# A change to a kernel

A Trainium2 kernel in raw Bass. Each change is traced through the code before it is run; then its result is given, and at the end why.

## The inputs

From the reference program:

~~~python
D_MODEL = 1024
BATCH = 1
SEQ = 256
DEPTH = 2
BRANCH_W = 512
N_BRANCH = 3
CONV_K = 3
POOL_WINDOWS = (2, 4, 8, 16)
N_POOL_GROUPS = 4
POOL_GROUP_W = BRANCH_W // N_POOL_GROUPS
N_HEADS = 8
N_KV_HEADS = 2
HEAD_DIM = 64
KV_W = N_KV_HEADS * HEAD_DIM
WINDOW = 128
BLOCK = 128
ROPE_THETA = 10000.0
NEG_INF = -1e30
D_FF = 3584
N_EXPERTS = 8
TOP_K = 2
D_FF_EXPERT = 1792
PLE_DIM = 256
EPS = 1e-6
OFF_CONV_C = BRANCH_W
OFF_CONV_U = 2 * BRANCH_W
OFF_POOL = 3 * BRANCH_W
OFF_Q = OFF_POOL + BRANCH_W
OFF_K = OFF_Q + N_HEADS * HEAD_DIM
OFF_V = OFF_K + KV_W
OFF_GATE = OFF_V + KV_W
D_IN = OFF_GATE + N_BRANCH * D_MODEL
kernel_name = 'hybrid_conv_pool_swa_moe_trunk'
_drawn_inputs = setup_inputs
def setup_inputs(seed: int = 0) -> dict:
    key = jax.random.key(seed)
    ks = jax.random.split(key, 24)
    def nrm(k, shape, scale):
        return jax.random.normal(k, shape, jnp.float32) * scale
    def gain(k, shape):
        return 1.0 + 0.01 * jax.random.normal(k, shape, jnp.float32)
    n_dense = (DEPTH + 1) // 2
    n_moe = DEPTH // 2
    return {
        'x': nrm(ks[0], (BATCH, SEQ, D_MODEL), 1.0),
        'p': nrm(ks[1], (DEPTH, BATCH, SEQ, PLE_DIM), 1.0),
        'positions': jnp.broadcast_to(jnp.arange(SEQ, dtype=jnp.int32), (BATCH, SEQ)),
        'norm_mix_g': gain(ks[2], (DEPTH, D_MODEL)),
        'w_in': nrm(ks[3], (DEPTH, D_MODEL, D_IN), D_MODEL ** -0.5),
        'conv_w': nrm(ks[4], (DEPTH, CONV_K, BRANCH_W), CONV_K ** -0.5),
        'pool_w': nrm(ks[5], (DEPTH, N_POOL_GROUPS, POOL_GROUP_W, POOL_GROUP_W), POOL_GROUP_W ** -0.5),
        'pool_scale': 1.0 + 0.1 * jax.random.normal(ks[6], (DEPTH, BRANCH_W), jnp.float32),
        'attn_sinks': nrm(ks[7], (DEPTH, N_HEADS), 1.0),
        'w_branch': nrm(ks[8], (DEPTH, N_BRANCH, BRANCH_W, D_MODEL), BRANCH_W ** -0.5),
        'w_out': nrm(ks[9], (DEPTH, D_MODEL, D_MODEL), D_MODEL ** -0.5),
        'norm_ffn_g': gain(ks[10], (DEPTH, D_MODEL)),
        'ffn_w_gu': nrm(ks[11], (n_dense, D_MODEL, 2 * D_FF), D_MODEL ** -0.5),
        'ffn_w_down': nrm(ks[12], (n_dense, D_FF, D_MODEL), D_FF ** -0.5),
        'moe_router': nrm(ks[13], (n_moe, D_MODEL, N_EXPERTS), D_MODEL ** -0.5),
        'moe_w_gu': nrm(ks[14], (n_moe, N_EXPERTS, D_MODEL, 2 * D_FF_EXPERT), D_MODEL ** -0.5),
        'moe_w_down': nrm(ks[15], (n_moe, N_EXPERTS, D_FF_EXPERT, D_MODEL), D_FF_EXPERT ** -0.5),
        'norm_ple_g': gain(ks[16], (DEPTH, D_MODEL)),
        'ple_w_proj': nrm(ks[17], (DEPTH, PLE_DIM, D_MODEL), PLE_DIM ** -0.5),
        'ple_w_gate': nrm(ks[18], (DEPTH, D_MODEL, D_MODEL), D_MODEL ** -0.5),
        'final_norm_g': gain(ks[19], (D_MODEL,)),
    }
def setup_inputs(seed=0):
    import zlib
    import numpy as np
    out = dict(_drawn_inputs(seed))
    spreads = {}
    factors = {'norm_mix_g': 2.716,
     'attn_sinks': 19.205,
     'norm_ffn_g': 13.046,
     'norm_ple_g': 200.0,
     'final_norm_g': 182.558,
     'p': 3.937,
     'ple_w_proj': 3.944,
     'ple_w_gate': 5.795}
    for name, (base, spread) in spreads.items():
        noise = np.random.default_rng([zlib.crc32(name.encode()), seed]).standard_normal(out[name].shape)
        drawn = base * np.exp(spread * noise) if base else spread * noise
        out[name] = __import__('jax').numpy.asarray(drawn.astype(out[name].dtype))
    for name, factor in factors.items():
        out[name] = (out[name] * factor).astype(out[name].dtype)
    return out
~~~

## The kernel

This version passes the check below. Parts that the changes do not touch are left out, as marked.

~~~python
from contextlib import ExitStack
import numpy as np
import concourse.bass as bass
from concourse import mybir
F32 = mybir.dt.float32
F32R = mybir.dt.float32r
I32 = mybir.dt.int32
U32 = mybir.dt.uint32
ALU = mybir.AluOpType
ACT = mybir.ActivationFunctionType
AX = mybir.AxisListType
P = 128
D = 1024
SEQ = 256
NB = SEQ // P
KD = D // P
DEPTH = 2
BW = 512
CH = BW // P
HEADS, KV_HEADS, HD = 8, 2, 64
HALF = HD // 2
D_FF = 3584
EXPERTS = 8
D_FFE = 1792
PLE = 256
EPS = 1e-6
NEG = -1e30
OFF_POOL, OFF_Q, OFF_K, OFF_GATE = 1536, 2048, 2560, 2816
RAW, SPLIT = 7, 3
TILE = 2048
BODY_F = 7
BODY_TILES = 3 * BODY_F
MIX, ATT, ATT_OUT = 2, 1, 11
PROJ_BANKS = [(0, 2), (0, 4)]
SCATTER_BANKS = (2, 0)
T_CHAN = 3
T_GATE = T_CHAN + 8
T_OUT = T_GATE + 18
FFN_BODIES = [D_FF // (256 * BODY_F), EXPERTS]
T_FFN = [T_OUT + 4, T_OUT + 5]
T_PROJ = [T_FFN[0] + BODY_TILES * FFN_BODIES[0], T_OUT + 4]
T_PLE = [T_PROJ[0] + 1, T_FFN[1] + BODY_TILES * FFN_BODIES[1]]
LAYER_T0 = [0, T_PLE[0] + 4]
N_TILES = LAYER_T0[1] + T_PLE[1] + 4
def swiglu_blocks(moe, kind, f):
    if moe:
        return (0,) if kind == "" else ()
    if f:
        return (0, 1) if kind == "" else ()
    return {"a": (), "b": (0,), "": (1,)}[kind]
# ... lines 51 to 72 left out
def turn_order(n):
    if n % 4 == 1:
        return [(b, half) for half in range(2) for b in range(NB)]
    return [(b, half) for b in range(NB) for half in range(2)]
def turn_bank(blk, half):
    return (6, 4)[half] + blk
def trunk(nc, x, p, positions, norm_mix_g, w_in, conv_w, pool_w, pool_scale, attn_sinks, w_branch,
# ... lines 80 to 82 left out
    with ctx:
        def sb(name, shape, dt=F32):
            return ctx.enter_context(nc.sbuf_tensor(name, shape, dt))
        def sem(name):
            return ctx.enter_context(nc.semaphore(name))
        raw = sb("raw", [P, RAW, TILE])
        split = sb("split", [P, SPLIT, 2, TILE], F32R)
        X = sb("X", [P, NB, D])
        Y = sb("Y", [P, NB, D])
        M = sb("M", [P, NB, D])
        g_row = sb("g_row", [P, D])
        hT = sb("hT", [P, 2, KD, SEQ], F32R)
# ... lines 95 to 110 left out
        router_sb = sb("router_sb", [P, KD, EXPERTS])
# ... lines 112 to 145 left out
        G = sb("G", [P, NB, P], F32R)
        GT = sb("GT", [P, SEQ], F32R)
# ... lines 148 to 165 left out
        ps = ctx.enter_context(nc.psum_tensor("ps", [P, 8, 512], F32))
        landed = [sem(f"landed{i}") for i in range(RAW)]
        hi_ready, lo_ready, tile_used = sem("hi_ready"), sem("lo_ready"), sem("tile_used")
# ... lines 169 to 171 left out
        pos_in, small_in, g_in = sem("pos_in"), sem("small_in"), sem("g_in")
# ... lines 173 to 178 left out
        turned, hT_hi, hT_lo = sem("turned"), sem("hT_hi"), sem("hT_lo")
        p_turned, pT_hi, pT_lo = sem("p_turned"), sem("pT_hi"), sem("pT_lo")
# ... lines 181 to 184 left out
        conv_v, pool_step, rcount_ready = sem("conv_v"), sem("pool_step"), sem("rcount_ready")
# ... lines 186 to 220 left out
        STREAMS = {1: (landed, hi_ready, lo_ready, tile_used),
                   2: (landed2, hi_ready2, lo_ready2, tile_used2)}
        def slot(t, s, n):
            return split[:, t % SPLIT, s, :].rearrange("p (k n) -> p k n", n=n)
        def raw_slot(t, n):
            return raw[:, t % RAW, :].rearrange("p (k n) -> p k n", n=n)
        def wait_product(eng, b, last, signal, n, t, i=0, per=0, stream=1):
            if b == last:
                eng.wait_ge(STREAMS[stream][3], t + 1 + i * per)
            else:
                eng.wait_ge(signal, n)
        def wait_half(eng, b, nh, signal, n0, t, i=0, per=0):
            if (b, nh) == (NB - 1, 1):
                eng.wait_ge(tile_used, t + 1 + i * per)
            else:
                eng.wait_ge(signal, n0 + 2 * b + nh + 1)
        def cols(nh):
            return slice(nh * 512, (nh + 1) * 512)
        def scores_of(u):
            return sc[:, :] if u % 3 == 2 else tmp[:, u % 3 * 512:(u % 3 + 1) * 512]
        def halves(a):
            return a.rearrange("p (h n) -> p h n", h=2)
        def two_banks(b0):
            return ps[:, b0:b0 + 2, :]
        block = ctx.enter_context(nc.Block())
        @block.sync
        def _(sp):
            def fetch(t, parts, i=0, per=0, stream=1):
                land, _, lo, _ = STREAMS[stream]
                if t >= RAW:
                    sp.wait_ge(lo, t - RAW + 1 + i * per)
                for dst, src in parts:
                    sp.dma_start(dst, src).then_inc(land[t % RAW], 32 // len(parts))
            def rows(w, k0, nk, c0, n):
                return w[k0 * P:(k0 + nk) * P, c0:c0 + n].rearrange("(k p) n -> p k n", p=P)
# ... lines 256 to 273 left out
            def experts(stream, t0):
                with sp.Fori(0, EXPERTS) as e:
                    gu = moe_w_gu[0, bass.ds(e, 1)].rearrange("e k n -> (e k) n")
                    dn = moe_w_down[0, bass.ds(e, 1)].rearrange("e k n -> (e k) n")
                    ffn(stream, t0, gu, dn, D_FFE, 0, e)
            for b in range(NB):
                sp.dma_start(X[:, b, :], x[0, b * P:(b + 1) * P, :]).then_inc(x_in[b], 16)
            for l in range(DEPTH):
# ... lines 282 to 304 left out
                if l:
# ... lines 306 to 308 left out
                    with sp.If(more > 0):
                        sp.wait_ge(lo_ready, u)
                        for land in landed2:
                            sp.sem_inc(land, 32 * (BODY_TILES // RAW))
# ... lines 313 to 323 left out
        def on_all(row):
            return row.broadcast_to([P, row.shape[-1]])
        @block.gpsimd
        def _(pool):
# ... lines 328 to 347 left out
            pool.wait_ge(consts, 9)
            def layer_loads(l):
                if l:
                    pool.wait_ge(mixed_done, l)
                    pool.wait_ge(pool_lo, 2 * l)
                    pool.wait_ge(conv_lo, 2 * l)
                    pool.wait_ge(probs, 6 * l)
                pool.dma_start(poolw_sb[:, :, :], pool_w[l].rearrange("g c d -> c g d")).then_inc(small_in, 16)
                for k in range(3):
                    pool.dma_start(convw_sb[:, :, k], conv_w[l, k].rearrange("(c p) -> p c", p=P),
                                   allow_slow_non_contiguous=True
                                   ).then_inc(small_in, 16)
                pool.dma_start(pscale_sb[:, :], pool_scale[l].rearrange("(c p) -> p c", p=P),
                               allow_slow_non_contiguous=True
                               ).then_inc(small_in, 16)
                pool.dma_start(sinks_sb[:, :], on_all(attn_sinks[l:l + 1, :])).then_inc(small_in, 16)
            def rms(n):
                for b in range(NB):
                    pool.wait_ge(ms_ready, 2 * (NB * n + b + 1))
                    pool.tensor_scalar(rstd[:, b:b + 1], ms[:, b, 0:1], ms[:, b, 1:2], EPS, ALU.add, ALU.add
                                       ).then_inc(ms_plus, 1)
                    pool.wait_ge(ms_plus, NB * n + b + 1)
                    pool.tensor_tensor(rstd[:, b:b + 1], rstd[:, b:b + 1], power[:, :], ALU.pow
                                       ).then_inc(rstd_ready, 1)
                if n + 1 < len(gains):
                    pool.wait_ge(y_ready, 2 * NB * (n + 1))
                    pool.dma_start(g_row[:, :], on_all(gains[n + 1])).then_inc(g_in, 16)
            def pooling(l):
                step = CH * (CH + 1) // 2 + 2 * CH
                n = l * step
                def chain(ins, n):
                    ins.then_inc(pool_step, 1)
                    pool.wait_ge(pool_step, n)
                pool.wait_ge(conv_v, 2 * (l + 1))
                for g in range(CH):
                    pool.wait_ge(chan_out, 2 * l + g // 2 + 1)
                    if g:
                        pool.wait_ge(pooled_ready, CH * l + g)
                    src, w = upool[:, g, :], 1
                    for k in range(g + 1):
                        dst = wsum[:, k % 2, :]
                        n += 1
                        chain(pool.tensor_tensor(dst[:, 16:], src[:, 16:], src[:, 16 - w:16 - w + SEQ], ALU.add), n)
                        src, w = dst, 2 * w
                    n += 1
                    chain(pool.tensor_scalar(wsum[:, (g + 1) % 2, 16:], src[:, 16:], 1.0 / w, None, ALU.mult), n)
                    n += 1
                    mean = wsum[:, (g + 1) % 2, :]
                    chain(pool.tensor_tensor(mean[:, 16:15 + w], src[:, 16:15 + w], rcount[:, 0:w - 1],
                                             ALU.mult), n)
                    pool.tensor_tensor(pooled[:, g, :], mean[:, 16:], upool[:, g, 16:], ALU.subtract
                                       ).then_inc(pooled_ready, 1)
            layer_loads(0)
            pool.wait_ge(rcount_ready, 1)
            pool.dma_start(router_sb[:, :, :],
                           moe_router[0].rearrange("(k p) e -> p k e", p=P)).then_inc(small_in, 16)
            for l in range(DEPTH):
                for n in range(3):
                    if l and n == 2:
                        pool.wait_ge(logit_done, NB)
                        pool.memset(ye[:, :, :].bitcast(U32), 0).then_inc(ye_lo[1], 2)
                        pool.memset(GT[:, :].bitcast(U32), 0).then_inc(gT_ready[1], 1)
                    if n == 1:
                        pooling(l)
                    rms(3 * l + n)
                    if l == 0 and n == 1:
                        layer_loads(1)
                        pool.wait_ge(pooled_ready, CH)
                        pool.dma_start(p_sb, p[1, 0].rearrange("(b p) n -> p b n", p=P)).then_inc(p_in[1], 16)
            rms(6)
        @block.scalar
        def _(act):
            def split_hi(t, i=0, per=0, stream=1):
                land, hi, _, used = STREAMS[stream]
                visits = BODY_TILES // RAW if per else 0
                act.wait_ge(land[t % RAW], 32 * (t // RAW + 1) + i * (32 * visits))
                if t >= SPLIT:
                    act.wait_ge(used, t - SPLIT + 1 + i * per)
                act.activation(split[:, t % SPLIT, 0, :], raw[:, t % RAW, :], ACT.Copy).then_inc(hi, 1)
            def turn_hi(n, places=None):
                for at, (b, half) in enumerate(turn_order(n)):
                    if places is None or at in places:
                        act.wait_ge(turned, 4 * n + at + 1)
                        act.activation(hT[:, 0, 4 * half:4 * half + 4, b * P:(b + 1) * P],
                                       ps[:, turn_bank(b, half), :].rearrange("p (k n) -> p k n", k=4),
                                       ACT.Copy).then_inc(hT_hi, 1)
            def mean_square(b, nh, ready, count):
                act.wait_ge(ready, count)
                act.activation(Y[:, b, cols(nh)], X[:, b, cols(nh)], ACT.Square, scale=D ** -0.5,
                               accum_out=ms[:, b, nh:nh + 1]).then_inc(ms_ready, 1)
            def yn_hi_of(b):
                act.wait_ge(y_ready, 2 * (NB * 4 + b + 1))
                act.activation(yn[:, 0, b], Y[:, b, :], ACT.Copy).then_inc(yn_hi, 1)
            def proj_out_of(l, b):
                wait_half(act, b, 1, proj_done, 3 * l, LAYER_T0[l] + T_PROJ[l])
                act.activation(halves(M[:, b, :]), two_banks(PROJ_BANKS[l][b]), ACT.Copy
                               ).then_inc(proj_out, 1)
            def p_hi(l, bank):
                act.wait_ge(p_turned, l + 1)
                act.activation(pT[:, 0], ps[:, bank, :].rearrange("p (k n) -> p k n", k=2), ACT.Copy
                               ).then_inc(pT_hi, 1)
            def softmax_exp(l, u):
                nh, n = (4, P) if u < 2 else (2, SEQ)
                h0 = 4 * u if u < 2 else 2 * (u - 2)
                act.wait_ge(masked, 6 * l + u + 1)
                for h in range(nh):
                    s = scores_of(u)[:, h * n:(h + 1) * n]
                    act.activation(s, s, ACT.Exp, bias=nmx[:, u % 2, h:h + 1],
                                   accum_out=den[:, u % 2, h:h + 1])
                act.activation(esk[:, u % 2, 0:nh], esk[:, u % 2, 0:nh], ACT.Exp).then_inc(exped, 1)
            def body(s, nb, moe, t0, i, last_split):
# ... lines 459 to 461 left out
                for step, kind, f in body_schedule(moe):
# ... lines 463 to 480 left out
                    elif step == "gather":
                        gather_hi(s, 2 + i * 2)
                    elif step == "close" and moe:
                        act.wait_ge(STREAMS[stream][3], t0 + BODY_TILES + i * BODY_TILES)
                        act.wait_ge(ws_ready[s], 1 + i)
# ... lines 486 to 488 left out
            def gather_hi(s, n):
                for half in range(2):
                    act.wait_ge(gathered[s], n + half + 1)
                    act.activation(xe[:, 0, 4 * half:4 * half + 4, :],
                                   ps[:, 2 + half, :].rearrange("p (k n) -> p k n", k=4), ACT.Copy
                                   ).then_inc(xe_hi[s], 1)
            def experts(s, t0):
                gather_hi(s, 0)
                if s == 2:
                    act.wait_ge(tile_used, LAYER_T0[1] + T_PLE[1])
                    act.sem_inc(hi_ready2, BODY_TILES)
                    for t in range(2):
                        split_hi(BODY_TILES + t, stream=2)
                with act.Fori(0, EXPERTS - 1) as e:
                    body(s, 1, True, t0, e, 2)
                body(s, 1, True, t0, EXPERTS - 1, 0)
            act.dma_start(pos_i[:, :], positions[0].rearrange("(b p) -> p b", p=P),
                          allow_slow_non_contiguous=True).then_inc(pos_in, 16)
            act.dma_start(freq[:, :], on_all(inv_freq)).then_inc(pos_in, 16)
            act.dma_start(g_row[:, :], on_all(gains[0])).then_inc(g_first, 16)
            act.dma_start(p_sb, p[0, 0].rearrange("(b p) n -> p b n", p=P)).then_inc(p_in[0], 16)
            for b in range(NB):
                for nh in range(2):
                    mean_square(b, nh, x_in[b], 16)
            p_hi(0, 0)
            turn_hi(0)
            split_hi(0)
            act.wait_ge(rope_ang, 1)
            act.activation(sin2[:, :, 1, :], ang[:, 0], ACT.Sin).then_inc(rope_ready, 1)
            act.activation(sin2[:, :, 0, :], ang[:, 0], ACT.Sin, scale=-1.0).then_inc(rope_ready, 1)
            act.activation(cos1[:, :, :], ang[:, 1], ACT.Sin).then_inc(rope_ready, 1)
            split_hi(1)
            for l in range(DEPTH):
                t0 = LAYER_T0[l]
                for j in range(T_CHAN):
                    split_hi(t0 + j + 2)
                for b in range(NB):
                    wait_product(act, b, NB - 1, kv_done, l + 1, t0 + 2)
                    act.activation(v_sb[:, b, :], ps[:, b, P:2 * P], ACT.Copy).then_inc(v_ready, 1)
                for j in range(8):
                    split_hi(t0 + T_CHAN + j + 2)
                    if j < 2:
                        act.wait_ge(tile_used, t0 + T_CHAN + j + 1)
                        act.activation(c_sb[:, 2 * j:2 * j + 2, :],
                                       ps[:, 2 + j, :].rearrange("p (c n) -> p c n", c=2), ACT.Copy
                                       ).then_inc(c_copied, 1)
                    if j in (4, 5):
                        act.wait_ge(conv_y, 2 * l + j - 3)
                        act.activation(brv[:, 0, 2 * (j - 4):2 * (j - 4) + 2, :], ctmp, ACT.Copy
# ... lines 538 to 544 left out
                    if j in (6, 7):
                        act.wait_ge(tile_used, t0 + T_CHAN + j + 1)
                        act.activation(upool[:, 2 * (j - 6):2 * (j - 6) + 2, 16:],
                                       ps[:, j - 2, :].rearrange("p (c n) -> p c n", c=2), ACT.Copy
                                       ).then_inc(chan_out, 1)
                for c in range(6):
                    for step in range(3):
                        split_hi(t0 + T_GATE + 3 * c + step + 2)
                        at = 3 * c + step
                        if 0 <= at - ATT - 2 < 6:
# ... lines 555 to 576 left out
                if l == 0:
                    act.activation(router_split[:, :, 0], router_sb[:, :, :], ACT.Copy).then_inc(router_hi, 1)
                turn_hi(4 * l + 1)
                for i in range(3):
# ... lines 581 to 645 left out
        def _(dve):
            done = [0]
            def chain(ins):
                done[0] += 1
                ins.then_inc(dve_step, 1)
                dve.wait_ge(dve_step, done[0])
            def split_lo(t, i=0, per=0, stream=1):
                _, hi, lo, _ = STREAMS[stream]
                dve.wait_ge(hi, t + 1 + i * per)
                dve.tensor_tensor(split[:, t % SPLIT, 1, :], raw[:, t % RAW, :],
                                  split[:, t % SPLIT, 0, :].bitcast(F32), ALU.subtract).then_inc(lo, 1)
            def norm(n, b):
                if n:
                    dve.wait_ge(g_in, 16 * n)
                else:
                    dve.wait_ge(g_first, 16)
                dve.wait_ge(rstd_ready, NB * n + b + 1)
                for nh in range(2):
                    dve.scalar_tensor_tensor(out=Y[:, b, cols(nh)], in0=X[:, b, cols(nh)],
                                             scalar=rstd[:, b:b + 1], in1=g_row[:, cols(nh)],
                                             op0=ALU.mult, op1=ALU.mult).then_inc(y_ready, 1)
            def turn_lo(n, places=None):
                for at, (b, half) in enumerate(turn_order(n)):
                    if places is None or at in places:
                        dve.wait_ge(hT_hi, 4 * n + at + 1)
                        ks = slice(4 * half, 4 * half + 4)
                        dve.tensor_tensor(hT[:, 1, ks, b * P:(b + 1) * P],
                                          ps[:, turn_bank(b, half), :].rearrange("p (k n) -> p k n", k=4),
                                          hT[:, 0, ks, b * P:(b + 1) * P].bitcast(F32), ALU.subtract
                                          ).then_inc(hT_lo, 1)
            def yn_lo_of(b):
                dve.wait_ge(yn_hi, b + 1)
                dve.tensor_tensor(yn[:, 1, b], Y[:, b, :], yn[:, 0, b].bitcast(F32), ALU.subtract
                                  ).then_inc(yn_lo, 1)
            def p_lo(l, bank):
                dve.wait_ge(pT_hi, l + 1)
                dve.tensor_tensor(pT[:, 1], ps[:, bank, :].rearrange("p (k n) -> p k n", k=2),
                                  pT[:, 0].bitcast(F32), ALU.subtract).then_inc(pT_lo, 1)
            def add_half_to_x(b, nh, bank, signal):
                dve.tensor_tensor(X[:, b, cols(nh)], ps[:, bank, :], X[:, b, cols(nh)], ALU.add
                                  ).then_inc(signal, 1)
            def add_to_x(b, b0, signal):
                dve.tensor_tensor(halves(X[:, b, :]), two_banks(b0), halves(X[:, b, :]), ALU.add
                                  ).then_inc(signal, 1)
# ... lines 690 to 706 left out
            def take_probs(l, u):
                dve.wait_ge(pr_turned, 6 * l + u + 1)
                dve.tensor_copy(prT[:, :, :], ps[:, 7, :].rearrange("p (c n) -> p c n", c=4)
                                ).then_inc(prT_ready, 1)
# ... lines 711 to 727 left out
            def scale_probs(l, u):
                nh = 4 if u < 2 else 2
                dve.wait_ge(exped, 6 * l + u + 1)
                chain(dve.tensor_tensor(rden[:, 0:nh], den[:, u % 2, 0:nh], esk[:, u % 2, 0:nh], ALU.add))
                chain(dve.reciprocal(rden[:, 0:nh], rden[:, 0:nh]))
                s3 = scores_of(u).rearrange("p (h n) -> p h n", h=nh)
                for h in range(nh):
                    ins = dve.tensor_scalar(s3[:, h, :], s3[:, h, :], rden[:, h:h + 1], None, ALU.mult)
                ins.then_inc(probs, 1)
            def build_g(s, col, signal):
                for b in range(NB):
                    ins = dve.tensor_scalar(G[:, b, :], slot_row[:, :], rank[:, b, bass.ds(col, 1)], None,
                                            ALU.is_equal)
                ins.then_inc(signal, 1)
            def gather_lo(s, n):
                for half in range(2):
                    dve.wait_ge(xe_hi[s], n + half + 1)
                    ks = slice(4 * half, 4 * half + 4)
                    dve.tensor_tensor(xe[:, 1, ks, :], ps[:, 2 + half, :].rearrange("p (k n) -> p k n", k=4),
                                      xe[:, 0, ks, :].bitcast(F32), ALU.subtract).then_inc(xe_lo[s], 1)
# ... lines 748 to 788 left out
            def experts(s, t0):
                dve.sem_inc(x_ffn[s], 1)
                if s == 2:
# ... lines 792 to 796 left out
                    for t in range(2):
                        split_lo(BODY_TILES + t, stream=2)
                with dve.Fori(0, EXPERTS - 1) as e:
                    body(s, 1, True, t0, e, 2)
# ... lines 801 to 804 left out
            PI = float(np.pi)
            def parts(value, bits, count):
                got = []
                for _ in range(count):
                    e = int(np.floor(np.log2(abs(value))))
                    q = 2.0 ** (e - bits + 1)
                    got.append(float(np.floor(value / q) * q))
                    value -= got[-1]
                return got
            dve.wait_ge(pos_in, 32)
            chain(dve.tensor_copy(pos_f[:, :], pos_i[:, :]))
            for b in range(NB):
                ins = dve.tensor_scalar(ang[:, 0, b, :], freq[:, :], pos_f[:, b:b + 1], None, ALU.mult)
            chain(ins)
            for period, bits, count in ((4096 * 2 * PI, 7, 6), (2 * PI, 11, 4)):
                chain(dve.tensor_scalar(turns[:, 0], ang[:, 0], 1.0 / period, 12582912.0, ALU.mult, ALU.add))
                chain(dve.tensor_scalar(turns[:, 0], turns[:, 0], -12582912.0, None, ALU.add))
                for part in parts(period, bits, count):
                    chain(dve.scalar_tensor_tensor(out=ang[:, 0], in0=turns[:, 0], scalar=-part, in1=ang[:, 0],
                                                   op0=ALU.mult, op1=ALU.add))
            chain(dve.tensor_scalar(ang[:, 1], ang[:, 0], PI / 2, None, ALU.add))
            chain(dve.tensor_scalar(turns[:, 1], ang[:, 1], PI, -2 * PI, ALU.is_gt, ALU.mult))
            chain(dve.tensor_tensor(ang[:, 1], ang[:, 1], turns[:, 1], ALU.add))
            dve.tensor_scalar(ang[:, :, :, :], ang[:, :, :, :], 3.1415925, -3.1415925, ALU.min, ALU.max
                              ).then_inc(rope_ang, 1)
            dve.wait_ge(consts, 9)
            chain(dve.tensor_scalar(rcount[:, :], slot_row[:, 0:16], 1.0, None, ALU.add))
            dve.reciprocal(rcount[:, :], rcount[:, :]).then_inc(rcount_ready, 1)
            for b in range(NB):
                norm(0, b)
            p_lo(0, 0)
            turn_lo(0)
            split_lo(0)
            split_lo(1)
            for l in range(DEPTH):
                t0 = LAYER_T0[l]
                for j in range(2):
                    split_lo(t0 + j + 2)
                if l == 0:
                    dve.wait_ge(rope_ready, 3)
                for b in range(NB):
                    wait_product(dve, b, NB - 1, q_done, l + 1, t0 + 1)
                    rotate(ps[:, 4 + b, :], [q_rot[:, b, :].rearrange("p (h d) -> p h d", h=HEADS)], HEADS, b, 4 * l + b)
                split_lo(t0 + 4)
                for b in range(NB):
                    wait_product(dve, b, NB - 1, kv_done, l + 1, t0 + 2)
                    dve.wait_ge(v_ready, NB * l + b + 1)
                    rotate(ps[:, b, 0:P], [kdup[:, b, :, c, :] for c in range(2)], KV_HEADS, b,
                           4 * l + NB + b)
                chain(dve.memset(vpad[:, :, 0:2], 0.0))
                for j in range(8):
                    split_lo(t0 + T_CHAN + j + 2)
                    cs = slice(2 * (j % 2), 2 * (j % 2) + 2)
                    if j in (2, 3):
                        dve.wait_ge(tile_used, t0 + T_CHAN + j + 1)
                        dve.wait_ge(c_copied, 2 * l + j - 1)
                        dve.tensor_tensor(vpad[:, cs, 2:], ps[:, 4 + j, :].rearrange(
                            "p (c n) -> p c n", c=2), c_sb[:, cs, :], ALU.mult).then_inc(conv_v, 1)
                    if j in (4, 5):
                        dve.wait_ge(small_in, 16 + 96 * (l + 1))
                        dve.wait_ge(conv_v, 2 * l + j - 3)
                        for c in range(2):
# ... lines 867 to 869 left out
                            for k in (1, 2):
                                chain(dve.scalar_tensor_tensor(
                                    out=cacc[:, c, :], in0=vpad[:, ch, k:k + SEQ],
                                    scalar=convw_sb[:, ch, k:k + 1], in1=cacc[:, c, :],
                                    op0=ALU.mult, op1=ALU.add))
                        dve.wait_ge(tile_used, t0 + T_CHAN + j + 1)
                        dve.tensor_tensor(ctmp, ps[:, j - 2, :].rearrange("p (c n) -> p c n", c=2), cacc,
                                          ALU.mult).then_inc(conv_y, 1)
# ... lines 878 to 1037 left out
        def _(pe):
            def product(dst, lh, rh, start, stop):
                pe.matmul(dst, lh[0], rh[0], start=start, stop=False)
                pe.matmul(dst, lh[0], rh[1], start=False, stop=False)
                return pe.matmul(dst, lh[1], rh[0], start=False, stop=stop)
            def pair(buf, *index):
                return [buf[(slice(None), s) + index] for s in range(2)]
            def tile_pair(t, n, k, cols):
                return [slot(t, s, n)[:, k, cols] for s in range(2)]
            def turn(n, src, ready, places=None):
                for at, (b, half) in enumerate(turn_order(n)):
                    if places is None or at in places:
                        pe.wait_ge(*ready(b, half))
                        for k in range(4):
                            ins = pe.transpose(ps[:, turn_bank(b, half), k * P:(k + 1) * P],
                                               src[:, b, (4 * half + k) * P:(4 * half + k + 1) * P],
                                               ident[:, :])
                        ins.then_inc(turned, 1)
            def y_of(n):
                return lambda b, half: (y_ready, 2 * (NB * n + b) + half + 1)
            def turn_p(l, bank):
                pe.wait_ge(p_in[l], 16)
                for k in range(2):
                    for b in range(NB):
                        ins = pe.transpose(ps[:, bank, k * SEQ + b * P:k * SEQ + (b + 1) * P],
                                           p_sb[:, b, k * P:(k + 1) * P], ident[:, :])
                ins.then_inc(p_turned, 1)
            def tokens(b):
                return slice(b * P, (b + 1) * P)
            def wide(t, tiles, n_tiles, lhs, banks, ready, done=None, between=None):
                for b in range(NB):
                    for condition in ready(b):
                        pe.wait_ge(*condition)
                    for i in tiles:
                        if b == 0:
                            pe.wait_ge(lo_ready, t + i + 1)
                        for nh in range(2):
                            for k in range(2):
# ... lines 1076 to 1082 left out
                        if b == NB - 1:
                            ins.then_inc(tile_used, 1)
            def att_scores(l, u):
                b = 0 if u < 2 else 1
# ... lines 1087 to 1098 left out
            def att_turn(l, u):
                pe.wait_ge(probs, 6 * l + u + 1)
                if u:
                    pe.wait_ge(prT_ready, 6 * l + u)
                for i in range(4):
                    ins = pe.transpose(ps[:, 7, i * P:(i + 1) * P], scores_of(u)[:, i * P:(i + 1) * P],
                                       ident[:, :])
                ins.then_inc(pr_turned, 1)
# ... lines 1107 to 1124 left out
            def first_chunk(t0, i):
                for b in range(NB):
                    pe.wait_ge(hT_lo, 8 + 2 * (b + 1))
                    for half in range(2):
                        if b == 0:
                            pe.wait_ge(lo_ready, t0 + half + 1 + i * BODY_TILES)
                        for k in range(4):
                            ins = product(ps[:, 4 + b, :], pair(hT, 4 * half + k, tokens(b)),
# ... lines 1133 to 1137 left out
                        if b == NB - 1:
                            ins.then_inc(tile_used, 1)
                    if b == 0:
                        ins.then_inc(gu_done, 1)
            def turn_chunk(s, nb, f, i):
                pe.wait_ge(act_ready[s], nb * (f + 1) + i * (nb * BODY_F))
                for k in range(2):
                    for b in range(nb):
                        ins = pe.transpose(ps[:, 6 + f % 2, (k * nb + b) * P:(k * nb + b + 1) * P],
                                           tmp[:, b * 256 + k * P:b * 256 + (k + 1) * P], ident[:, :])
                ins.then_inc(a_turned[s], 1)
# ... lines 1149 to 1221 left out
            def scatter(s, b, n):
                bank = SCATTER_BANKS[b]
                for nh in range(2):
                    for k in range(2):
                        ins = pe.matmul(ps[:, bank + nh, :], GT[:, tokens(b)], ye[:, k, nh * 512:(nh + 1) * 512],
                                        start=k == 0, stop=k == 1)
                ins.then_inc(scattered[s], 1)
            def gather(s):
                for k in range(KD):
                    for m, (b, part) in enumerate(((0, 0), (0, 1), (1, 0), (1, 1))):
                        ins = pe.matmul(ps[:, 2 + k // 4, k % 4 * P:(k % 4 + 1) * P],
                                        yn[:, part, b, k * P:(k + 1) * P], G[:, b, :],
                                        start=m == 0, stop=m == 3)
                    if k % 4 == 3:
                        ins.then_inc(gathered[s], 1)
            def logits(b):
                pe.wait_ge(hT_lo, 24 + 2 * (b + 1))
                for k in range(KD):
                    for s in range(2):
                        ins = pe.matmul(ps[:, 6, b * 2 * EXPERTS:(b + 1) * 2 * EXPERTS],
                                        hT[:, s, k, tokens(b)],
                                        router_split[:, k].rearrange("p s e -> p (s e)"),
                                        start=k + s == 0, stop=k + s == KD)
                ins.then_inc(logit_done, 1)
            def experts(s, t0):
                pe.wait_ge(g_ready[s], 1)
                if s == 1:
                    pe.wait_ge(yn_lo, NB)
                gather(s)
                with pe.Fori(0, EXPERTS) as e:
                    body(s, 1, True, t0, e)
                pe.wait_ge(ye_lo[s], 2 * (EXPERTS + 1))
                pe.wait_ge(gT_ready[s], EXPERTS + 1)
                pe.wait_ge(xe_lo[s], 2 * (EXPERTS + 1))
                for b in range(NB):
                    scatter(s, b, EXPERTS * NB + b)
            def proj_part(b, nh):
                t = LAYER_T0[1] + T_PROJ[1]
                if b + nh == 0:
                    pe.wait_ge(lo_ready, t + 1)
                    pe.wait_ge(x_out, 4 + 2)
                for k in range(2):
                    ins = product(ps[:, PROJ_BANKS[1][b] + nh, :], pair(pT, k, tokens(b)),
                                  tile_pair(t, D, k, slice(nh * 512, (nh + 1) * 512)), k == 0, k == 1)
                ins.then_inc(tile_used if b and nh else proj_done, 1)
            pe.wait_ge(consts, 9)
            turn_p(0, 0)
            turn(0, Y, y_of(0))
            pe.wait_ge(pT_lo, 1)
            for l in range(DEPTH):
                t0 = LAYER_T0[l]
                for b in range(NB):
                    if l and b:
                        turn(4 * l, Y, y_of(3 * l), (2, 3))
                    pe.wait_ge(hT_lo, 16 * l + 2 * (b + 1))
                    for i in range(2):
                        t = t0 + i
                        if b == 0:
                            pe.wait_ge(lo_ready, t + 1)
                        for k in range(4):
                            ins = product(ps[:, 4 + b, :], pair(hT, 4 * i + k, tokens(b)),
                                          tile_pair(t, 512, k, slice(0, 512)), i + k == 0, i == 1 and k == 3)
                        if b == NB - 1:
                            ins.then_inc(tile_used, 1)
                    if b == 0:
                        ins.then_inc(q_done, 1)
                t = t0 + 2
                pe.wait_ge(lo_ready, t + 1)
                for b in range(NB):
                    for k in range(KD):
                        ins = product(ps[:, b, 0:256], pair(hT, k, tokens(b)),
                                      tile_pair(t, 256, k, slice(0, 256)), k == 0, k == KD - 1)
                    if b == 0:
                        ins.then_inc(kv_done, 1)
                ins.then_inc(tile_used, 1)
                for j, bank in enumerate((2, 3, 6, 7, 2, 3, 4, 5)):
                    t = t0 + T_CHAN + j
                    pe.wait_ge(lo_ready, t + 1)
                    if j in (4, 5):
                        pe.wait_ge(c_copied, 2 * l + j - 3)
                    if j == 6:
                        pe.wait_ge(rot_ready, 4 * (l + 1))
                    for c in range(2):
                        for k in range(KD):
                            ins = product(ps[:, bank, c * SEQ:(c + 1) * SEQ],
                                          tile_pair(t, 256, k, slice(c * P, (c + 1) * P)),
                                          pair(hT, k, slice(0, SEQ)), k == 0, k == KD - 1)
                    ins.then_inc(tile_used, 1)
                    if j == 5:
                        pe.wait_ge(rot_ready, 4 * (l + 1))
# ... lines 1312 to 1325 left out
                for c in range(6):
                    r, nh = c // 2, c % 2
                    for step in range(3):
                        t = t0 + T_GATE + 3 * c + step
                        at = 3 * c + step
                        pe.wait_ge(lo_ready, t + 1)
                        if step < 2:
                            for b in range(NB):
# ... lines 1334 to 1343 left out
                        else:
# ... lines 1345 to 1348 left out
                            for b in range(NB):
# ... lines 1350 to 1355 left out
                                if b == 0:
                                    ins.then_inc(branch_done, 1)
                        ins.then_inc(tile_used, 1)
                        if at == MIX:
                            pe.wait_ge(pooled_ready, CH * (l + 1))
                            pe.wait_ge(small_in, 16 + 96 * (l + 1))
                            pe.wait_ge(conv_y, 2 * (l + 1))
                            for g in range(CH):
# ... lines 1364 to 1413 left out
                if l == 0:
                    pe.wait_ge(pT_lo, 2)
                    turn(4, Y, y_of(3), (0, 1))
_INS = ["x", "p", "positions", "norm_mix_g", "w_in", "conv_w", "pool_w", "pool_scale", "attn_sinks",
        "w_branch", "w_out", "norm_ffn_g", "ffn_w_gu", "ffn_w_down", "moe_router", "moe_w_gu",
        "moe_w_down", "norm_ple_g", "ple_w_proj", "ple_w_gate", "final_norm_g"]
def kernel(**inputs):
# ... lines 1421 to 1426 left out
    args = [nc.dram_tensor(f"{n}_dram", a.shape, mybir.dt.from_np(a.dtype), kind="ExternalInput").ap()
            for n, a in arrays.items()]
    out = nc.dram_tensor("out_dram", (1, SEQ, D), F32, kind="ExternalOutput").ap()
# ... lines 1430 to 1433 left out
~~~

## The check

Each version is built for the chip and then run in the instruction-level simulator with its race detector on. The run must end, and the outputs must be finite and agree with the reference within bounds. A version can fail by a data race, a semaphore race, a deadlock, NaN or inf, wrong values, a read of memory that it has not written, or a refusal by the build. The simulator fills memory that was never written with NaN and refuses most reads of bytes that still belong to an earlier tile.

## Change 1, to the kernel above

~~~diff
--- before.py
+++ after.py
@@ -369,6 +369,10 @@
                     pool.wait_ge(ms_plus, NB * n + b + 1)
                     pool.tensor_tensor(rstd[:, b:b + 1], rstd[:, b:b + 1], power[:, :], ALU.pow
                                        ).then_inc(rstd_ready, 1)
+                if n == 0:
+                    layer_loads(0)
+                    pool.dma_start(router_sb[:, :, :],
+                                   moe_router[0].rearrange("(k p) e -> p k e", p=P)).then_inc(small_in, 16)
                 if n + 1 < len(gains):
                     pool.wait_ge(y_ready, 2 * NB * (n + 1))
                     pool.dma_start(g_row[:, :], on_all(gains[n + 1])).then_inc(g_in, 16)
@@ -378,6 +382,7 @@
                 def chain(ins, n):
                     ins.then_inc(pool_step, 1)
                     pool.wait_ge(pool_step, n)
+                pool.wait_ge(rcount_ready, 1)
                 pool.wait_ge(conv_v, 2 * (l + 1))
                 for g in range(CH):
                     pool.wait_ge(chan_out, 2 * l + g // 2 + 1)
@@ -397,10 +402,6 @@
                                              ALU.mult), n)
                     pool.tensor_tensor(pooled[:, g, :], mean[:, 16:], upool[:, g, 16:], ALU.subtract
                                        ).then_inc(pooled_ready, 1)
-            layer_loads(0)
-            pool.wait_ge(rcount_ready, 1)
-            pool.dma_start(router_sb[:, :, :],
-                           moe_router[0].rearrange("(k p) e -> p k e", p=P)).then_inc(small_in, 16)
             for l in range(DEPTH):
                 for n in range(3):
                     if l and n == 2:
@@ -510,18 +511,19 @@
             for b in range(NB):
                 for nh in range(2):
                     mean_square(b, nh, x_in[b], 16)
-            p_hi(0, 0)
+            split_hi(0)
             turn_hi(0)
-            split_hi(0)
+            split_hi(1)
             act.wait_ge(rope_ang, 1)
             act.activation(sin2[:, :, 1, :], ang[:, 0], ACT.Sin).then_inc(rope_ready, 1)
             act.activation(sin2[:, :, 0, :], ang[:, 0], ACT.Sin, scale=-1.0).then_inc(rope_ready, 1)
             act.activation(cos1[:, :, :], ang[:, 1], ACT.Sin).then_inc(rope_ready, 1)
-            split_hi(1)
             for l in range(DEPTH):
                 t0 = LAYER_T0[l]
                 for j in range(T_CHAN):
                     split_hi(t0 + j + 2)
+                    if l == 0 and j == 0:
+                        p_hi(0, 3)
                 for b in range(NB):
                     wait_product(act, b, NB - 1, kv_done, l + 1, t0 + 2)
                     act.activation(v_sb[:, b, :], ps[:, b, P:2 * P], ACT.Copy).then_inc(v_ready, 1)
@@ -816,12 +818,19 @@
             for b in range(NB):
                 ins = dve.tensor_scalar(ang[:, 0, b, :], freq[:, :], pos_f[:, b:b + 1], None, ALU.mult)
             chain(ins)
-            for period, bits, count in ((4096 * 2 * PI, 7, 6), (2 * PI, 11, 4)):
+            def take_off(period, bits, count):
                 chain(dve.tensor_scalar(turns[:, 0], ang[:, 0], 1.0 / period, 12582912.0, ALU.mult, ALU.add))
                 chain(dve.tensor_scalar(turns[:, 0], turns[:, 0], -12582912.0, None, ALU.add))
                 for part in parts(period, bits, count):
                     chain(dve.scalar_tensor_tensor(out=ang[:, 0], in0=turns[:, 0], scalar=-part, in1=ang[:, 0],
                                                    op0=ALU.mult, op1=ALU.add))
+            take_off(4096 * 2 * PI, 7, 6)
+            for b in range(NB):
+                norm(0, b)
+            turn_lo(0, (0, 1))
+            split_lo(0)
+            turn_lo(0, (2, 3))
+            take_off(2 * PI, 11, 4)
             chain(dve.tensor_scalar(ang[:, 1], ang[:, 0], PI / 2, None, ALU.add))
             chain(dve.tensor_scalar(turns[:, 1], ang[:, 1], PI, -2 * PI, ALU.is_gt, ALU.mult))
             chain(dve.tensor_tensor(ang[:, 1], ang[:, 1], turns[:, 1], ALU.add))
@@ -830,16 +839,13 @@
             dve.wait_ge(consts, 9)
             chain(dve.tensor_scalar(rcount[:, :], slot_row[:, 0:16], 1.0, None, ALU.add))
             dve.reciprocal(rcount[:, :], rcount[:, :]).then_inc(rcount_ready, 1)
-            for b in range(NB):
-                norm(0, b)
-            p_lo(0, 0)
-            turn_lo(0)
-            split_lo(0)
             split_lo(1)
             for l in range(DEPTH):
                 t0 = LAYER_T0[l]
-                for j in range(2):
-                    split_lo(t0 + j + 2)
+                split_lo(t0 + 2)
+                if l == 0:
+                    p_lo(0, 3)
+                split_lo(t0 + 3)
                 if l == 0:
                     dve.wait_ge(rope_ready, 3)
                 for b in range(NB):
@@ -1265,26 +1271,24 @@
                                   tile_pair(t, D, k, slice(nh * 512, (nh + 1) * 512)), k == 0, k == 1)
                 ins.then_inc(tile_used if b and nh else proj_done, 1)
             pe.wait_ge(consts, 9)
-            turn_p(0, 0)
             turn(0, Y, y_of(0))
-            pe.wait_ge(pT_lo, 1)
             for l in range(DEPTH):
                 t0 = LAYER_T0[l]
-                for b in range(NB):
-                    if l and b:
+                for b, i in ((0, 0), (0, 1), (1, 0), (1, 1)) if l else ((0, 0), (1, 0), (0, 1), (1, 1)):
+                    if l and (b, i) == (1, 0):
                         turn(4 * l, Y, y_of(3 * l), (2, 3))
                     pe.wait_ge(hT_lo, 16 * l + 2 * (b + 1))
-                    for i in range(2):
-                        t = t0 + i
-                        if b == 0:
-                            pe.wait_ge(lo_ready, t + 1)
-                        for k in range(4):
-                            ins = product(ps[:, 4 + b, :], pair(hT, 4 * i + k, tokens(b)),
-                                          tile_pair(t, 512, k, slice(0, 512)), i + k == 0, i == 1 and k == 3)
-                        if b == NB - 1:
-                            ins.then_inc(tile_used, 1)
                     if b == 0:
+                        pe.wait_ge(lo_ready, t0 + i + 1)
+                    for k in range(4):
+                        ins = product(ps[:, 4 + b, :], pair(hT, 4 * i + k, tokens(b)),
+                                      tile_pair(t0 + i, 512, k, slice(0, 512)), i + k == 0, i == 1 and k == 3)
+                    if b == NB - 1:
+                        ins.then_inc(tile_used, 1)
+                    elif i == 1:
                         ins.then_inc(q_done, 1)
+                if l == 0:
+                    turn_p(0, 3)
                 t = t0 + 2
                 pe.wait_ge(lo_ready, t + 1)
                 for b in range(NB):
@@ -1294,6 +1298,8 @@
                     if b == 0:
                         ins.then_inc(kv_done, 1)
                 ins.then_inc(tile_used, 1)
+                if l == 0:
+                    pe.wait_ge(pT_lo, 1)
                 for j, bank in enumerate((2, 3, 6, 7, 2, 3, 4, 5)):
                     t = t0 + T_CHAN + j
                     pe.wait_ge(lo_ready, t + 1)
~~~

### Trace

1. The diff, in order.
 - Pool `rms`: after the rstd loop of n == 0 come `layer_loads(0)` and the router DMA (`small_in`).
 - `pooling`: gains `rcount_ready >= 1`; the block before the layer loop that held the loads and that wait goes.
 - ACT prologue: `p_hi(0, 0)` goes; order is now split_hi(0), turn_hi(0), split_hi(1), sines. `p_hi(0, 3)` follows split_hi(2).
 - DVE prologue: the range reduction becomes `take_off`; norm, turn_lo and split_lo(0) move between its two calls. `p_lo(0, 3)` goes between split_lo(2) and split_lo(3).
 - PE: `turn_p` moves from bank 0 at the start to bank 3 after the q products; q products are reordered in layer 0 (banks 4, 5); `pT_lo >= 1` moves to just before the channel tiles.

2. Pool loads. Does the DVE/PE test `small_in >= 16 + 96*(l+1)` = 112 still mean everything landed? layer_loads gives 1 + 3 + 1 + 1 = 6 DMAs, 96, and the router 16, total 112. layer_loads(1) is behind `mixed_done` and behind pooling(0), so its increments come after the first-layer use: PE tests 112 at MIX before the pool matmuls. `layer_loads(0)` has no waits. Only rms(0) meets `n == 0`, so it is issued once. The first visible readers, DVE at j = 4 and PE at MIX, test 112. The count holds.

3. The removed wait. `rcount` is read only in `pooling`, at `rcount[:, 0:w - 1]`. The new wait stands at the head of pooling, on the reading engine. The removal is in fact necessary: DVE now runs norm(0) before the reciprocal that raises `rcount_ready`, and norm needs `rstd_ready` from rms(0). With the old wait before rms(0) there would be a cycle; with it in pooling(0), after rms(0), there is none.

4. Prologue across engines: is there a cycle?
 - ACT: mean_square x4 (x_in), split_hi(0) (landed[0] >= 32; t = 0 < SPLIT, no used wait), hi_ready 1, then turn_hi waiting turned 1..4.
 - Pool: ms_ready 2 and 4, giving rstd_ready 1, 2.
 - DVE: pos_in 32, first take_off, norm: g_first 16 and rstd_ready 1, 2; y_ready reaches 4. Pool's g_row reload waits y_ready 4, so DVE has read the old gains.
 - PE: turn(0) on y_ready 1, 2, 3, 4, giving turned 1..4.
 - ACT: hT_hi 1..4. DVE: turn_lo for hT_hi 1, 2, split_lo(0) on hi_ready 1, turn_lo for 3, 4.
 - ACT: split_hi(1), then waits rope_ang. DVE's second take_off and the ang steps need nothing further from ACT; rope_ang rises, the sines follow. DVE: rcount, split_lo(1) on hi_ready 2.
 No engine waits on something behind itself.

5. Range reduction split in two. Is `ang[:, 0]` or `turns` disturbed, or read stale by DVE? The Trainium skill's Vector page says consecutive Vector instructions do not make a read-after-write safe without a semaphore. Every take_off instruction goes through `chain`, which waits its own `dve_step`; the intervening norm/turn_lo/split_lo instructions do not touch dve_step, so each count is met by only one increment. They write Y, hT and split under their own names. Whether `turns` is a view of another buffer is in left-out lines. ACT reads ang after rope_ang. Closed on the printed lines.

6. q products, layer 0. turn_order(0): (0,0) bank 6, (0,1) bank 4, (1,0) bank 7, (1,1) bank 5.
 - (b,i) = (0,0): hT_lo >= 2, so banks 6 and 4 have been read; lo_ready >= 1; bank 4 start at k = 0.
 - (1,0): hT_lo >= 4, so bank 5 has been read; tile 0; start; tile_used 1.
 - (0,1): lo_ready >= 2; bank 4 continues, stop at k = 3; q_done 1.
 - (1,1): tile_used 2.
 Does an open group get its bits cleared? The Trainium skill's PSUM page limits a first matmul's clearing to its own 2 KiB bank; bank 4 and bank 5 are different, so both groups keep their partial sums.
 tile_used 1 comes after both blocks have read tile 0, so split_hi(3) into slot 0 at used >= 1 is ordered. DVE's b = 1 test, tile_used >= 2, comes after (1,1).

7. q products, layer 1: (0,0), (0,1), turn of places (2, 3), (1,0), (1,1). q_done after (0,1), tile_used after (1,0) and (1,1). That is the old nest exactly, with the hT_lo test repeated at the same threshold.

8. Bank 3 and p. turn_p(0,3) waits p_in[0] >= 16; p_turned 1. Could bank 3 be in use? Earlier writes are to banks 4 to 7; k/v write 0 and 1; j = 0 writes bank 2, j = 1 bank 3. ACT p_hi reads bank 3 on p_turned, DVE p_lo on pT_hi 1, so their reads are ordered. PE waits pT_lo 1 before j = 0, so the bank-3 product comes after both reads. Its start at c = 0 overwrites the transposed data.

9. Deadlock around that point? ACT at p_hi waits p_turned, which needs PE (1,1): lo_ready 2, already given by split_lo(1). split_hi(2) is before p_hi with t = 2 < SPLIT, so DVE split_lo(2) gets hi_ready 3. DVE p_lo gets pT_hi, then split_lo(3) gets hi_ready 4 from split_hi(3) (landed[3], used 1). PE k/v needs lo_ready 3; then pT_lo. split_hi(4) needs used 2, from (1,1). DVE rotate needs rope_ready 3, raised earlier on ACT. All advance.

10. p_sb now lives longer. Who overwrites it? The p[1] load waits `pooled_ready >= CH`; that follows chan_out, from tile_used of j = 6, which PE raises after turn_p, and the Trainium skill's TensorE page has matmuls complete in program order. `p_sb` is used unindexed, so it may be a view whose base is left out. DVE's rotate writes come after p_lo, and pooling's wsum and pooled come after j = 6, so those would be ordered even if they shared bytes. Other aliases cannot be judged from the printed lines.

11. Weighing. No fault was found; the reorderings carry matching waits and counts. The riskiest new access is the transposed p in bank 3 against the channel product of j = 1, closed by `pe.wait_ge(pT_lo, 1)` before the j loop. What remains is hidden aliasing of `p_sb` or `turns`. The forecast is a pass.

Verdict before the run: it passes the check (chance of passing: 87 in 100).

### Result

The version passed the check.

## Why change 1 passed

A near version failed with a data race:

~~~text
PsumBankConflict: PSUM bank conflict (core 0): PE WRITE(ps) and the earlier Activation READ(ps) both use PSUM bank 5, partitions 0-31, and nothing orders them: the earlier instruction is Activation instruction #13 and engine PE is only synchronized with Activation instructions through #12.
Prior Instruction I-1217 : ACT Activation wait:S[turned]>=4 out=[dt.float32r@hT_set+1152:[[4096, 128], [256, 4], [1, 128]]] in=[dt.float32@ps_set+2560:[[4096, 128], [1, 512]], 0, 1, 0] func=ActivationFunctionType.Copy  update:S[hT_hi]++1
[cut]
~~~

From that version to this one:

~~~diff
--- before.py
+++ after.py
@@ -524,5 +524,5 @@
                     split_hi(t0 + j + 2)
                     if l == 0 and j == 0:
-                        p_hi(0, 0)
+                        p_hi(0, 3)
                 for b in range(NB):
                     wait_product(act, b, NB - 1, kv_done, l + 1, t0 + 2)
@@ -845,5 +845,5 @@
                 split_lo(t0 + 2)
                 if l == 0:
-                    p_lo(0, 0)
+                    p_lo(0, 3)
                 split_lo(t0 + 3)
                 if l == 0:
@@ -1278,5 +1278,5 @@
                     if l and (b, i) == (1, 0):
                         turn(4 * l, Y, y_of(3 * l), (2, 3))
-                    pe.wait_ge(hT_lo, 16 * l + 2 * b + i + 1)
+                    pe.wait_ge(hT_lo, 16 * l + 2 * (b + 1))
                     if b == 0:
                         pe.wait_ge(lo_ready, t0 + i + 1)
@@ -1289,6 +1289,5 @@
                         ins.then_inc(q_done, 1)
                 if l == 0:
-                    turn_p(0, 0)
-                    pe.wait_ge(pT_lo, 1)
+                    turn_p(0, 3)
                 t = t0 + 2
                 pe.wait_ge(lo_ready, t + 1)
@@ -1300,4 +1299,6 @@
                         ins.then_inc(kv_done, 1)
                 ins.then_inc(tile_used, 1)
+                if l == 0:
+                    pe.wait_ge(pT_lo, 1)
                 for j, bank in enumerate((2, 3, 6, 7, 2, 3, 4, 5)):
                     t = t0 + T_CHAN + j
~~~

The place that could most easily break is the first write to bank 5 in layer 0. `turn_bank(1, 1)` is 5, so the fourth transpose of `turn(0, ...)` lies there until ACT and DVE have copied it out. The q product (1, 0) then writes `ps[:, 4 + b, :]`, which is the same bank.

`pe.wait_ge(hT_lo, 16 * l + 2 * (b + 1))` gives 4 there. `turn_lo` raises `hT_lo` to 4 only after DVE's read of bank 5, itself behind ACT's fourth `hT_hi`, so both reads are over.

The near version waited for `16 * l + 2 * b + i + 1`, which is 3 for (1, 0). That covers three ACT copies. The message matches: the prior ACT read waits `turned` >= 4, starts at element 2560 = 5 * 512, and PE is synchronized one instruction short of it. For (0, 0) the near value was 1, but `lo_ready` >= 1 follows `turn_lo(0, (0, 1))` on DVE, so bank 4 was covered. (1, 0) has no `lo_ready` wait.

The deciding rule is in the message, and the Trainium skill's PSUM page agrees: two engines may not use one bank and quadrant at once. The simulator's pass says nothing about a chip (not run).

The trace in hindsight. Step 6 decided it: it gives (1, 0) the threshold 4 and notes that bank 5 has then been read. Step 11 ranked bank 3 as riskiest; the near run broke at bank 5.

One step is false. Step 8, "Its start at c = 0 overwrites the transposed data": c = 0 covers only columns 0 to 255; columns 256 to 511 are overwritten by c = 1 with its own start. The order it claims stands. Step 3 is loose where it says that `rcount` is read only in `pooling`: `dve.reciprocal(rcount[:, :], rcount[:, :])` reads it in place too, before `rcount_ready` rises, so the moved wait is unaffected.

Steps 5 and 10 left possible aliases of `turns` and `p_sb` to left-out lines. The pass shows no fault from them in the simulator, without showing those lines.

To carry over. When products are reordered so that a bank is written sooner after its transposes are copied out, check that the PE wait's threshold counts the last reader of that bank, and whether another wait on the path supplies what a lower count lacks.
